# A change to a kernel

A Trainium2 kernel in raw Bass. Each change is traced through the code before it is run; then its result is given, and at the end why.

## The inputs

From the reference program:

~~~python
D_MODEL = 1024
BATCH = 1
SEQ = 256
DEPTH = 2
CTX_LEN = 256
GRID_W = 64
NORM_EPS = 1e-6
N_BRANCHES = 3
GLA_HEADS = 4
GLA_DK = D_MODEL // (2 * GLA_HEADS)
GLA_DV = D_MODEL // GLA_HEADS
GLA_QK = GLA_HEADS * GLA_DK
GLA_V = GLA_HEADS * GLA_DV
GLA_RANK = 16
GLA_TEMP = 16.0
GLA_CHUNK = 64
HEAD_DIM = 128
ATT_Q_HEADS = D_MODEL // HEAD_DIM
ATT_KV_HEADS = ATT_Q_HEADS // 4
ATT_GROUP = ATT_Q_HEADS // ATT_KV_HEADS
ATT_Q = ATT_Q_HEADS * HEAD_DIM
ATT_KV = ATT_KV_HEADS * HEAD_DIM
ROPE_THETA = 10000.0
Q_BLOCK = 128
LRU_WIDTH = D_MODEL
LRU_BLOCKS = 8
LRU_BW = LRU_WIDTH // LRU_BLOCKS
LRU_C = 8.0
LRU_CONV = 4
LRU_CONV_LEFT = 2
D_FF = 2816
FFN_CONV = 3
FFN_CONV_LEFT = 1
IN_SPLITS = (GLA_QK, GLA_QK, GLA_V, GLA_V, GLA_RANK, GLA_RANK,
             ATT_Q, ATT_KV, ATT_KV, LRU_WIDTH, LRU_WIDTH, N_BRANCHES * D_MODEL)
D_IN = 2 * GLA_QK + 2 * GLA_V + 2 * GLA_RANK + ATT_Q + 2 * ATT_KV + 2 * LRU_WIDTH + N_BRANCHES * D_MODEL
~~~

The reference program's inputs, by name, type and shape:

~~~text
x: float32 [1, 256, 1024]
c: float32 [1, 1024]
ctx: float32 [1, 256, 1024]
c_ctx: float32 [1024]
w_ada: float32 [2, 1024, 6144]
b_ada: float32 [2, 6144]
norm_gains: float32 [2, 4, 1024]
w_in: float32 [2, 1024, 9760]
gla_w_decay: float32 [2, 2, 16, 512]
gla_b_decay: float32 [2, 2, 512]
gla_norm_g: float32 [2, 1024]
att_q_norm_g: float32 [2, 128]
att_k_norm_g: float32 [2, 128]
lru_conv_w: float32 [2, 4, 1024]
lru_conv_b: float32 [2, 1024]
lru_w_gates: float32 [2, 2, 2, 8, 128, 128]
lru_b_gates: float32 [2, 2, 2, 1024]
lru_lambda: float32 [2, 2, 1024]
w_branch: float32 [2, 3, 1024, 1024]
w_out: float32 [2, 1024, 1024]
ffn_w_up: float32 [2, 1024, 5632]
ffn_conv_w: float32 [2, 3, 5632]
ffn_conv_b: float32 [2, 5632]
ffn_w_down: float32 [2, 2816, 1024]
~~~

## The kernel

This version passes the check below. Parts that the changes do not touch are left out, as marked.

~~~python
from contextlib import ExitStack
import numpy as np
import concourse.bass as bass
from concourse import mybir
F32 = mybir.dt.float32
F32R = mybir.dt.float32r
I32 = mybir.dt.int32
ALU = mybir.AluOpType
ACT = mybir.ActivationFunctionType
AX_X = mybir.AxisListType.X
P = 128
D_MODEL, SEQ, CTX, DEPTH, GRID_W = 1024, 256, 256, 2, 64
TOK = CTX + SEQ
KT = D_MODEL // P
EPS = 1e-6
HEADS, DK, DV, RANK, TEMP, CHUNK = 4, 128, 256, 16, 16.0, 64
NCH = TOK // CHUNK
AQ, AKV, HD = 8, 2, 128
BLOCKS = 8
D_FF = 2816
FT = D_FF // P
UK, UC = 4, 256
RAW, HI, LEAD = 7, 3, 2
PCOLS = {}
_at = 0
for _n, _w in (("b_ada", 48), ("gains", 32), ("b_dec", 8), ("g_gla", 8), ("g_qk", 4), ("cw", 32), ("cb", 8),
               ("b_gate", 32), ("lam", 16), ("fw", 3 * 2 * FT), ("fb", 2 * FT)):
    PCOLS[_n] = (_at, _at + _w)
    _at += _w
NPAR = _at
CONSTS, READY = 15, 4
LN_EXP = "natural_log_exp_and_others"
DOWN_UNITS = -(-FT // UK)
DOWN_LAST = FT - UK * (DOWN_UNITS - 1)
LRP = 32
AK, AC = 2, 512
ADA_SUM = KT // AK
# ... lines 38 to 56 stand in the diff
        elif (_n, _i - 1) not in FIRST_PAIRS:
            UNIT += [(_l, _n, _i, _h, _q) for _h in range(UNITS_OF(_n))]
NU = len(UNIT)
for _u, (_, _, _, _, _q) in enumerate(UNIT):
    PAIR_UNIT.setdefault(_q, _u)
    LAST_UNIT[_q] = _u
NQ = len(PAIR_UNIT)
def first_unit(l, name, i=0):
    return PAIR_UNIT[PAIR_AT[l, name, i]]
# ... lines 66 to 69 left out
def ada_edges():
    lru, y, up, down = (first_unit(0, n) for n in ("g0", "y", "up", "down"))
# ... lines 72 to 77 left out
RING, RING_W, RING_A = [], {}, {}
# ... lines 79 to 86 left out
class Chain:
    def __init__(self, eng, sem):
        self.eng, self.sem, self.k = eng, sem, 0
    def link(self, ins):
        ins.then_inc(self.sem, 1)
        self.k += 1
        self.eng.wait_ge(self.sem, self.k)
def build(nc, xt, cvec, crow, weights, w_ada, w_ada_rows, w_gate, w_lr, w_dec, params, rope, out):
    with ExitStack() as ctx:
        def sb(name, shape, dt=F32):
            return ctx.enter_context(nc.sbuf_tensor(name, shape, dt))
        def sem(name):
            return ctx.enter_context(nc.semaphore(name))
        ident = sb("ident", [P, P])
        ones = sb("ones", [P, P])
        keep = sb("keep", [P, 2, P])
        par = sb("par", [P, DEPTH, NPAR])
# ... lines 104 to 107 left out
        gmod = sb("gmod", [P, DEPTH, 4, KT, 2])
        hbias = sb("hbias", [P, 32])
        sp = sb("sp", [P, 3, 16])
        ssum = sb("ssum", [P, TOK])
        g_end = sb("g_end", [P, 2, NCH])
        one, eps = sb("one", [P, 1]), sb("eps", [P, 1])
        gstat = sb("gstat", [P, 2, TOK // P])
# ... lines 115 to 122 left out
        def at(name, slot, shape, dt=F32, extra=0):
            size = 4 * int(np.prod(shape[1:]))
            assert slot * SLOT + extra + size <= slots * SLOT, (name, slot, size, slots)
            return nc.alloc_sbuf_tensor_at(name, shape, dt, offset=base + slot * SLOT + extra)
        def tiles(name, slot, n, dt=F32):
            return at(name, slot, [P, n, TOK], dt)
        X, H, WR, WH, M = 0, 8, 24, 24 + 2 * RAW, 24 + 2 * RAW + 2 * HI
        x = tiles("x", X, KT)
        hh, hl = tiles("hh", H, KT, F32R), tiles("hl", H + KT, KT, F32R)
        y2, sq = tiles("y2", H, KT), tiles("sq", H + KT, KT)
# ... lines 133 to 135 left out
        C = M + 51
# ... lines 137 to 146 left out
        gqk = at("gqk", M, [P, HEADS, 2, TOK])
# ... lines 148 to 167 left out
        mixed = tiles("mixed", M + 8, KT)
# ... lines 169 to 172 left out
        mh, ml = tiles("mh", M, KT, F32R), tiles("ml", M + 36, KT, F32R)
        SCRATCH = {"out": ((M + 20, M + 22, M + 24), (M + 26, M + 28, M + 30), (H + 8, H + 10, H + 12), M + 32, M + 33),
                   "down": ((H + 8, H + 10, H + 12), (H + 14, M + 44, M + 46), (H + 14, M + 44, M + 46), M + 48, M + 49)}
        sums_of = {n: [[tiles(f"{n}_{what}{i}", s_, 2) for what, s_ in zip(("squares", "scaled_squares", "cross"), v[i])]
# ... lines 177 to 182 stand in the diff
        ps = ctx.enter_context(nc.psum_tensor("ps", [P, 8, 512], F32))
        PAIR = [ps[:, 0:2], ps[:, 2:4]]
        PAIR_OUT = [ps[:, 4:6], ps[:, 6:8]]
        KEEP = keep[:].bitcast(I32)
        MOD = [mod[:, l] for l in range(DEPTH)]
        s_in = [sem(f"x_loaded{j}") for j in range(4)]
        s_cin, s_par, s_rope = sem("cond_loaded"), sem("params_loaded"), sem("rope_loaded")
# ... lines 190 to 200 left out
        s_sq, s_stat, s_r1, s_r2 = sem("squares_made"), sem("stat_done"), sem("root_made"), sem("next_root_made")
        s_sqp, s_xy, s_acc = sem("scaled_squares_made"), sem("cross_made"), sem("sums_added")
        s_cs, s_bs, s_S = sem("scaled_squares_summed"), sem("cross_summed"), sem("next_sum_made")
        s_ym, s_gain = sem("branch_scaled"), sem("gains_made")
        s_nt, s_hhi, s_hf, s_h = sem("scaled_made"), sem("h_hi_made"), sem("h_full_made"), sem("h_made")
        s_x = sem("x_updated")
# ... lines 207 to 215 left out
        s_prod, s_mix, s_evh, s_b = sem("product_made"), sem("mixed_made"), sem("split_hi_made"), sem("split_pairs_made")
# ... lines 217 to 224 left out
        s_lz, s_ltz, s_lt = sem("lru_logits_done"), sem("lru_logits_taken"), sem("lru_exps_made")
        s_lin, s_ls, s_lh = sem("lru_inputs_made"), sem("lru_sqrt_made"), sem("lru_h_made")
        s_c_act, s_c_dve = sem("act_chain"), sem("dve_chain")
# ... lines 228 to 238 stand in the diff
            return [s for s in range(2) if (s + 1) * CTX > c0]
        def prod_count(l, name, i):
            return 26 * l + {"y": 0, "up": 4}[name] + i + 1
        def split_count(l, name, i):
            return 34 * l + {"r": 0, "y": 4, "b2": 8, "up": 12}[name] + i + 1
# ... lines 244 to 247 left out
        def wait_pair_taken(eng, l, name, i):
            q = PAIR_AT[l, name, i]
            eng.wait_ge(taken[q % 2], q // 2 + 1)
        def wait_pair_used(eng, q):
            eng.wait_ge(s_used, LAST_UNIT[q] + 1)
        CHUNK_ORDER = [list(range(NCH)), [3, 2, 1, 0, 7, 6, 5, 4]]
        HSCALE = HD ** -0.5
# ... lines 255 to 257 left out
        def att_from(l, t):
            return 0 if t < AKV else c0_of(l)
        def att_items(l):
            ng = len(segs_of(c0_of(l)))
            return (0 if l == 0 else 16), [(h, g) for h in range(AQ) for g in range(2 - ng, 2)]
# ... lines 263 to 268 stand in the diff
        @block.sync
        def _(sp_):
            for j in range(2):
                sp_.dma_start(x[:, 2 * j:2 * j + 2], xt[:, 2 * j:2 * j + 2]).then_inc(s_in[j], 16)
            for n, (kind, v) in enumerate(RING):
# ... lines 274 to 277 left out
                if n >= RAW:
                    prev, pv = RING[n - RAW]
                    sp_.wait_ge(s_used if prev == "w" else s_adat, pv + 1)
                if kind == "w":
# ... lines 282 to 291 stand in the diff
        def _(pool):
            pool.dma_start(cin[:], cvec).then_inc(s_cin, 16)
            pool.dma_start(par[:], params).then_inc(s_par, 16)
            nc.gpsimd.memset(ident[:], 0.0).then_inc(s_const, 1)
# ... lines 296 to 347 left out
        def _(act):
            chain = Chain(act, s_c_act)
            link = chain.link
            A_ = nc.scalar.activation
            def hi(u):
                wait_raw(act, RING_W[u])
                if u >= HI:
                    act.wait_ge(s_used, u - HI + 1)
                A_(whi[u % HI][:], wraw[RING_W[u] % RAW][:], ACT.Copy).then_inc(s_hi, 1)
# ... lines 357 to 370 left out
            def branch(l, name, i, f):
                dst, norm = (mixed, 1) if name == "out" else (y2, 3)
                for s in segs_of(c0_of(l)):
                    c = slice(s * CTX, (s + 1) * CTX)
# ... lines 375 to 380 stand in the diff
                if name in ("b0", "b1", "b2"):
                    return
                wait_pair_used(act, q)
                if name == "gqk":
                    A_(gqk[:, i, 0, c0:], pair_[:, 0, c0:], ACT.Copy)
                    A_(gqk[:, i, 1, :], pair_[:, 1, :], ACT.Copy).then_inc(done, 1)
# ... lines 387 to 389 left out
                elif name == "akv" and i == 0:
                    A_(ak[:], pair_, ACT.Copy).then_inc(done, 1)
                elif name == "akv":
                    A_(av[:], pair_.rearrange("p a (b c) -> p (a b) c", c=256), ACT.Copy).then_inc(done, 1)
                elif name == "aq":
                    A_(aq[:, 2 * i:2 * i + 2, c0:], pair_[:, :, c0:], ACT.Copy).then_inc(done, 1)
                elif name == "lx":
                    for f in range(2):
                        t = 2 * i + f
                        ins = A_(xc[:, t], pair_[:, f], ACT.Identity, scale=pcol(l, "cw")[:, 2 * KT + t:2 * KT + t + 1],
                                 bias=pcol(l, "cb")[:, t:t + 1])
                    ins.then_inc(s_eva, 1)
                elif name == "r":
                    A_(pair_[:, :, c0:], pair_[:, :, c0:], ACT.Silu).then_inc(s_rs, 1)
                    if i < len(segs_of(c0)):
                        act.preload_act_table_set(LN_EXP)
                elif name == "y":
                    ev_free(l, name, i)
                    A_(ev[:, :, c0:], pair_[:, :, c0:], ACT.Gelu_apprx_tanh).then_inc(done, 1)
                elif name in ("g0", "g1", "g2"):
                    ev_free(l, name, i)
                    A_(ev[:, :, c0:], pair_[:, :, c0:], ACT.Tanh, scale=0.5).then_inc(done, 1)
                elif name in ("out", "down"):
                    m = 2 * l + (name == "down")
                    squares, scaled_squares, _ = sums_of[name][min(i, 1)]
                    act.wait_ge(s_gain, 4 * l + (1 if name == "out" else 3) + 1)
                    branch(l, name, i, 0)
                    branch(l, name, i, 1).then_inc(s_yt, 1)
# ... lines 418 to 426 stand in the diff
                        act.wait_ge(s_b, split_count(l, "up", i - 2))
                    for f in range(2):
                        t = 2 * i + f
                        ins = A_(fa[j][:, f, c0:], pair_[:, f, c0:], ACT.Identity,
                                 scale=pcol(l, "fw")[:, t + 2 * FT:t + 2 * FT + 1], bias=pcol(l, "fb")[:, t:t + 1])
                    ins.then_inc(s_eva, 1)
            def evac_second(q):
                l, name, i, _, _ = UNIT[PAIR_UNIT[q]]
                c0, two = c0_of(l), slice(2 * i, 2 * i + 2)
                if name == "y":
                    act.wait_ge(s_prod, prod_count(l, "y", i))
                    A_(bh[:, two, c0:], xc[:, two, c0:], ACT.Copy).then_inc(s_evh, 1)
                elif name == "b2":
                    act.wait_ge(s_mix, mix_count(l, "b2", i))
                    A_(mh[:, two, c0:], mixed[:, two, c0:], ACT.Copy, scale=0.5).then_inc(s_evh, 1)
                elif name == "up":
                    j = i % 2
                    wait_pair_taken(act, l, "up", i)
# ... lines 445 to 455 left out
            def root(dst, src, done):
                link(A_(dst, src, ACT.Ln, scale=1.0 / D_MODEL, bias=eps[:]))
                A_(dst, dst, ACT.Exp, scale=-0.5).then_inc(done, 1)
            def make_h(l, n, src, c0):
                shift, gain, u0 = (3, 2, first_unit(l, "up")) if n % 2 else (0, 0, first_unit(l, "gqk"))
                for k in range(KT):
                    act.wait_ge(s_gain, 4 * l + gain + 1) if n else act.wait_ge(s_c_gain, 1 + k // 2)
                    act.wait_ge(s_nt, KT * n + k + 1)
                    for dst, done in ((hh, s_hhi), (src, s_hf)):
                        for s in segs_of(c0):
                            c = slice(s * CTX, (s + 1) * CTX)
                            ins = A_(dst[:, k, c], src[:, k, c], ACT.Identity, scale=gmod[:, l, gain, k, s:s + 1],
                                     bias=MOD[l][:, 8 * shift + k, s:s + 1])
                        ins.then_inc(done, 1)
                    if k in ((2, 4) if n else (4, 5)):
# ... lines 471 to 477 stand in the diff
                    act.wait_ge(s_acc, 2 * m + 2)
# ... lines 479 to 499 stand in the diff
                load_first(act, k, 1)
            act.wait_ge(s_cin, 16)
# ... lines 502 to 504 left out
            for l in range(DEPTH):
                c0, segs = c0_of(l), segs_of(c0_of(l))
                def softplus():
# ... lines 508 to 510 left out
                    A_(sp[:, 1], pcol(l, "lam"), ACT.Relu, scale=-1.0).then_inc(s_sp, 1)
                if l == 0:
                    for j in range(2):
                        act.wait_ge(s_in[j], 16)
                        A_(sq[:, 2 * j:2 * j + 2], x[:, 2 * j:2 * j + 2], ACT.Square).then_inc(s_sq, 1)
# ... lines 516 to 545 left out
                def out_squares(h):
                    act.wait_ge(s_o, h + HEADS * l + 1)
                    for t in range(t_first, TOK // P):
                        ins = A_(go[:, t], ps[:, 4 + t // 2, DV * (t % 2):DV * (t % 2 + 1)], ACT.Square,
                                 accum_out=gstat[:, 0, t:t + 1])
# ... lines 551 to 685 left out
                    if a - 1 in LRU_AT:
                        lru_exps(LRU_AT.index(a - 1))
                for u in range(first_unit(l, "y", 1), first_unit(l, "up")):
# ... lines 689 to 701 stand in the diff
            link = chain.link
            V = nc.vector
            def lo(u):
                dve.wait_ge(s_hi, u + 1)
                s = RING_W[u] % RAW
                V.tensor_tensor(wlo[s][:], wraw[s][:], whi[u % HI][:].bitcast(F32), ALU.subtract).then_inc(s_lo, 1)
# ... lines 708 to 711 left out
            def take_mod(k):
# ... lines 713 to 716 left out
                V.tensor_tensor(mod[:, 0, t:t + 2, :], msum[:, 0:2],
                                pcol(0, "b_ada")[:, t:t + 2, None].broadcast_to([P, 2, 2]), ALU.add).then_inc(s_ada, 1)
            def ada_tile(j):
# ... lines 720 to 727 left out
                for s, dst in enumerate((products[:], w[:]) if inside else (PAIR_OUT[0], PAIR_OUT[1])):
                    ins = V.scalar_tensor_tensor(dst, w[:], 1.0, cond[:, s], ALU.mult, ALU.mult,
                                                 accum_out=mod[:, layer, t, s:s + 1])
# ... lines 731 to 748 left out
            def evac_first(q):
                l, name, i, _, _ = UNIT[PAIR_UNIT[q]]
                c0, pair_, done, two = c0_of(l), PAIR[q % 2], taken[q % 2], slice(2 * i, 2 * i + 2)
# ... lines 752 to 767 left out
                elif name in ("b0", "b1", "b2"):
                    wait_pair_used(dve, q)
                    wait_pair_taken(dve, l, "g" + name[1], i)
                    dst = mixed[:, two, c0:] if name == "b1" else ev[:, :, c0:]
                    V.scalar_tensor_tensor(dst, ev[:, :, c0:], 1.0, pair_[:, :, c0:], ALU.add, ALU.mult).then_inc(done, 1)
                    if name != "b1":
                        wait_pair_taken(dve, l, name, i)
                        V.tensor_tensor(mixed[:, two, c0:], mixed[:, two, c0:], ev[:, :, c0:], ALU.add).then_inc(s_mix, 1)
                elif name == "up":
                    j = i % 2
                    dve.wait_ge(s_eva, centre_count(l, "up", i))
                    for k, sh in ((0, -1), (2, 1)):
                        for f in range(2):
                            t = 2 * i + f
                            ins = shifted(fa[j][:, f], pair_[:, f], sh, k, "fw", l, 2 * FT * k + t, c0)
                        if k == 0:
                            link(ins)
# ... lines 785 to 803 stand in the diff
                    elif j == 1:
                        dve.wait_ge(s_sqp, 4 * m + i + 1)
                    else:
                        dve.wait_ge(s_xy, 4 * m + i + 1)
                    ins = V.tensor_tensor(a, a, v, ALU.add)
                if i == 1:
# ... lines 810 to 816 stand in the diff
            def evac_second(q):
                l, name, i, _, _ = UNIT[PAIR_UNIT[q]]
                c0, two = c0_of(l), slice(2 * i, 2 * i + 2)
                if name == "y":
                    dve.wait_ge(s_evh, split_count(l, name, i))
                    V.tensor_tensor(bl[:, two, c0:], xc[:, two, c0:], bh[:, two, c0:].bitcast(F32), ALU.subtract).then_inc(s_b, 1)
                elif name == "b2":
                    dve.wait_ge(s_evh, split_count(l, "b2", i))
                    V.scalar_tensor_tensor(ml[:, two, c0:], mixed[:, two, c0:], 0.5, mh[:, two, c0:].bitcast(F32),
                                           ALU.mult, ALU.subtract).then_inc(s_b, 1)
                elif name == "up":
                    j = i % 2
                    dve.wait_ge(s_fs, FT * l + i + 1)
                    V.tensor_tensor(fa[j][:, 1, c0:], fs[j][:, 0, c0:], fa[j][:, 1, c0:], ALU.mult).then_inc(s_prod, 1)
                    dve.wait_ge(s_evh, split_count(l, "up", i))
                    V.tensor_tensor(fl[:, i, c0:], fa[j][:, 1, c0:], fh[:, i, c0:].bitcast(F32), ALU.subtract)\
                        .then_inc(s_b, 1)
# ... lines 834 to 843 left out
            def scaled_tile(n, k, src, c0, root_):
                dve.wait_ge(s_r2, n + 1)
                if n:
                    dve.wait_ge(s_x, KT * (n - 1) + k + 1)
                V.tensor_tensor(src[:, k, c0:], x[:, k, c0:], root_[:, c0:], ALU.mult).then_inc(s_nt, 1)
            def low_tile(n, k, src, c0):
                dve.wait_ge(s_hf, KT * n + k + 1)
                V.tensor_tensor(hl[:, k, c0:], src[:, k, c0:], hh[:, k, c0:].bitcast(F32), ALU.subtract).then_inc(s_h, 1)
            def branch_tile(m, k, src, name, c0):
                V.tensor_tensor(src[:, k, c0:], src[:, k, c0:], root1[name][:, c0:], ALU.mult).then_inc(s_ym, 1)
            def residual_tile(m, k, src, c0):
                dve.wait_ge(s_ym, KT * m + k + 1)
                V.tensor_tensor(x[:, k, c0:], x[:, k, c0:], src[:, k, c0:], ALU.add).then_inc(s_x, 1)
            def boundary(l, name):
                m, c0, q = 2 * l + (name == "down"), c0_of(l), PAIR_AT[l, name, 3]
                u0 = LAST_UNIT[q] + 1
                src, dst = (mixed, mixed) if name == "out" else (y2, nt0)
                def add_first_tile(j, ready_, count):
                    v = sums_of[name][0][j][:, 0, c0:]
# ... lines 863 to 880 stand in the diff
                dve.wait_ge(s_yt, 4 * m + 4)
                cross(l, name, 6, 7, sums_of[name][2][2]).then_inc(s_tadd, 1)
                add_first_tile(0, s_tsq, 2 * m + 1)
                add_first_tile(1, s_tsq, 2 * m + 2)
                add_first_tile(2, s_tadd, 2 * m + 1).then_inc(s_tadd, 1)
                lo(LATE[m])
                wait_pair_taken(dve, l, name, 3)
                cross(l, name, 7, 8, sums_of[name][2][2]).then_inc(s_xy, 1)
                dve.wait_ge(s_r1, m + 1)
# ... lines 890 to 894 left out
                V.tensor_tensor(ssum[:, c0:], w, ssum[:, c0:], ALU.add).then_inc(s_S, 1)
                for k in range(KT + 1):
                    if k < KT:
                        branch_tile(m, k, src, name, c0)
                        residual_tile(m, k, src, c0)
                        scaled_tile(n, k, dst, h0, root2[name])
                    if k:
# ... lines 902 to 907 stand in the diff
            V.memset(csil32[:], 0.0).then_inc(s_ready, 1)
            link(V.memset(scanmask[:], 1.0))
            link(V.memset(scanmask[:, :, 0:1], 0.0))
# ... lines 911 to 914 left out
            for j in (2, 3):
                two = slice(2 * j, 2 * j + 2)
                dve.wait_ge(s_in[j], 16)
                V.tensor_tensor(sq[:, two], x[:, two], x[:, two], ALU.mult).then_inc(s_xs, 1)
            dve.wait_ge(s_sq, 2)
            V.tensor_tensor(sq[:, 0:2], sq[:, 0:2], sq[:, 2:4], ALU.add).then_inc(s_xs, 1)
            dve.wait_ge(s_par, 16)
            for l in range(DEPTH):
# ... lines 923 to 935 left out
                        scaled_tile(0, k, nt0, 0, root2["down"])
# ... lines 937 to 1198 left out
                def r_lo(i):
                    two = slice(2 * i, 2 * i + 2)
                    dve.wait_ge(s_evh, split_count(l, "r", i))
                    V.tensor_tensor(bl[:, two, c0:], gqk[:, i, :, c0:], bh[:, two, c0:].bitcast(F32), ALU.subtract)\
                        .then_inc(s_b, 1)
                u3, r_at = first_unit(l, "g1"), first_unit(l, "g0")
                for a in range(LRU_PAIRS + 1):
# ... lines 1206 to 1213 left out
                        r_lo(2)
                        r_lo(3)
                    if a - 1 in LRU_AT:
# ... lines 1217 to 1222 stand in the diff
                        dve.wait_ge(s_ada, SUBS + 2)
                        gains(0, 1).then_inc(s_gain, 1)
                    if l == 0 and u == first_unit(0, "out", 1):
# ... lines 1226 to 1232 stand in the diff
                        gains(0, 3).then_inc(s_gain, 1)
                    if l == 0 and u == ADA_FFN[-1]:
# ... lines 1235 to 1241 stand in the diff
            def ada_round(k, r):
                for j in range(4):
                    ins = mm(ps[32 * j:32 * j + 32, 5 + 2 * (k % 2), 0:SUB], csil32[:, 4 * r + j, :], ada_first[k][:, r, j, :],
                             start=r == 0, stop=r == 1, tile_position=(0, 32 * j))
                ins.then_inc(s_round, 1)
            def ada_pick(k):
                pe.wait_ge(s_rowc, k + 1)
                pe.wait_ge(s_ada, k) if k else None
                for f in range(SUB // P):
                    ins = nc.tensor.transpose(ps[:, 4, f * P:(f + 1) * P], ada_rows[:, f * P:(f + 1) * P], ident[:])
                ins.then_inc(s_red, 1)
# ... lines 1253 to 1259 stand in the diff
                if name == "b1":
                    n0, items = att_items(l)
                    pe.wait_ge(s_alo, n0 + len(items) // 2 * (h + 1))
                elif name == "b0":
                    pe.wait_ge(s_b, split_count(l, "r", 2 * h + 1))
                elif name == "b2":
                    pe.wait_ge(s_b, split_count(l, "y", 2 * h + 1))
                elif name == "out":
# ... lines 1268 to 1273 stand in the diff
                s, dst = RING_W[u] % RAW, PAIR[q % 2]
                nk = DOWN_LAST if name == "down" and h == m - 1 else UK
                x_hi, x_lo = operands(name)
                if k == 0:
                    if h == 0 and q >= 2:
                        pe.wait_ge(taken[j], q // 2)
                    pe.wait_ge(s_hi, u + 1)
                    ready(l, name, i, h)
                if k == 4:
                    pe.wait_ge(s_lo, u + 1)
                w = whi[u % HI] if k < 4 else wlo[s]
                if name == "gv" or (name, i) == ("akv", 1):
                    rows = (k,) if k < 4 else (2 * k - 8, 2 * k - 7)
                    for r in rows:
                        for x_ in ((x_hi, x_lo) if k < 4 else (x_hi,)):
                            for kk in range(nk):
                                first = h == 0 and k < 4 and kk == 0 and x_ is x_hi and r % 2 == 0
                                ins = mm(dst[:, r // 2, 256 * (r % 2):256 * (r % 2 + 1)],
# ... lines 1292 to 1297 stand in the diff
                    both = name == "lx" or name == "akv" or (name == "gqk" and r == 1)
                    c = 0 if both else c0
# ... lines 1300 to 1306 stand in the diff
            def parts(u, a, b):
                for k in range(a, b):
                    part(u + k // 6, k % 6)
            def tile_part(u, kk, n, steps):
                l, name, i, h, q = UNIT[u]
                c0, dst, s, k = c0_of(l), PAIR[q % 2], RING_W[u] % RAW, UK * h + kk
# ... lines 1313 to 1318 left out
                for part in steps:
                    w, x_ = ((whi[u % HI], hh), (whi[u % HI], hl), (wlo[s], hh))[part]
# ... lines 1321 to 1324 left out
                    for r in range(2):
                        c = 0 if name == "gqk" and r == 1 else c0
                        ins = mm(dst[:, r, c:], w[:, kk, r * P:(r + 1) * P], x_[:, k, c:], start=k == 0 and part == 0,
# ... lines 1328 to 1333 stand in the diff
                ada_round(k, 1)
            def low_rank(l):
                pe.wait_ge(s_lrw, 16 * (l + 1))
# ... lines 1337 to 1343 left out
            def first_pairs(u, n):
# ... lines 1345 to 1349 left out
                    ada_pick(2)
                step(0, (0,))
# ... lines 1352 to 1357 stand in the diff
                        ada_pick(kk + 3)
                    if n == 0 and kk == 3:
# ... lines 1360 to 1363 left out
                    if n == 0 and kk == 1:
                        ada_pick(4)
                if n == 0:
# ... lines 1367 to 1372 stand in the diff
                    if n == 0 and s == 0:
                        ada_pick(7)
# ... lines 1375 to 1381 stand in the diff
                ready_, n, done = ((s_sq, 2 + m + 1, s_stat), (s_sqp, 4 * m + 4, s_cs), (s_xy, 4 * m + 4, s_bs))[j]
                pe.wait_ge(ready_, n)
# ... lines 1384 to 1401 stand in the diff
                c0, segs = c0_of(l), segs_of(c0_of(l))
                if l == 0:
                    for _ in range(5):
# ... lines 1405 to 1615 left out
                u3 = first_unit(l, "g1")
                for a in range(LRU_PAIRS):
                    parts(u3 + 2 * a, 0, 12)
# ... lines 1619 to 1634 stand in the diff
        w = np.concatenate([w, np.zeros((P * k_tiles - w.shape[0], w.shape[1]), w.dtype)])
    got = []
    for cols in order:
# ... lines 1638 to 1643 stand in the diff
    q0, k0, v0, r0, lr0 = 0, 512, 1024, 2048, 3072
    aq0, ak0, lx0, y0, gate0 = 3104, 4128, 4640, 5664, 6688
    tile = lambda base, t: np.arange(base + P * t, base + P * (t + 1))
    weights, w_ada, w_gate, w_lr = [], [], [], []
    for l in range(DEPTH):
# ... lines 1649 to 1651 left out
        def branches(n):
            return units(g["w_branch"][l, n], pair(0)[:4])
        parts = {
            "gqk": units(w_in, [np.concatenate([tile(q0, h), tile(k0, h)]) for h in range(HEADS)]),
            "gv": units(w_in, pair(v0)[:4]), "r": units(w_in, pair(r0)[:4]), "aq": units(w_in, pair(aq0)[:4]),
            "akv": units(w_in, pair(ak0)[:2]), "lx": units(w_in, pair(lx0)[:4]), "y": units(w_in, pair(y0)[:4]),
            "g0": gates(0), "g1": gates(1), "g2": gates(2), "b0": branches(0), "b1": branches(1), "b2": branches(2),
# ... lines 1659 to 1664 stand in the diff
            weights.append(parts[name][u:u + 1])
        if l == 0:
            for s in range(SUBS):
# ... lines 1668 to 1707 left out
def kernel(**inputs):
# ... lines 1709 to 1711 left out
    arrays, args = {}, []
    for name, a in lay_out(inputs).items():
# ... lines 1714 to 1721 stand in the diff
~~~

## The check

Each version is built for the chip and then run in the instruction-level simulator with its race detector on. The run must end, and the outputs must be finite and agree with the reference within bounds. A version can fail by a data race, a semaphore race, a deadlock, NaN or inf, wrong values, a read of memory that it has not written, or a refusal by the build. The simulator fills memory that was never written with NaN and refuses most reads of bytes that still belong to an earlier tile.

## Change 1, to the kernel above

~~~diff
--- before.py
+++ after.py
@@ -38,19 +38,21 @@
 ADA_CHUNKS = DEPTH * 6 * D_MODEL // AC
 ADA_UNITS = 6 * D_MODEL // AC * ADA_SUM
 def UNITS_OF(name):
-    return DOWN_UNITS if name == "down" else 2
+    return {"down": DOWN_UNITS, "last": FT // 2}.get(name, 2)
 PAIR_ORDER = ([("gqk", 0), ("gqk", 1), ("gv", 0), ("gqk", 2), ("gv", 1), ("gqk", 3), ("gv", 2), ("akv", 0), ("gv", 3),
                ("akv", 1)] + [("aq", i) for i in range(4)] + [(n, i) for n in ("lx", "r") for i in range(4)]
               + [(n, i) for i in range(4) for n in ("g1", "b1")]
               + [(n, i) for i in range(4) for n in ("g0", "b0")] + [("y", i) for i in range(4)]
               + [(n, i) for i in range(4) for n in ("g2", "b2")] + [("out", i) for i in range(4)]
-              + [("up", i) for i in range(FT)] + [("down", i) for i in range(4)])
+              + [("up", i) for i in range(FT)])
+def pairs_of(l):
+    return PAIR_ORDER + ([("down", i) for i in range(4)] if l < DEPTH - 1 else [("last", i) for i in range(2)])
 FIRST_PAIRS = (("gqk", 0), ("up", 0))
 UNIT, PAIR_UNIT, LAST_UNIT, PAIR_AT = [], {}, {}, {}
 for _l in range(DEPTH):
-    for _n, _i in PAIR_ORDER:
+    for _n, _i in pairs_of(_l):
         PAIR_AT[_l, _n, _i] = len(PAIR_AT)
-    for _n, _i in PAIR_ORDER:
+    for _n, _i in pairs_of(_l):
         _q = PAIR_AT[_l, _n, _i]
         if (_n, _i) in FIRST_PAIRS:
             UNIT += [(_l, _n, _i + _p, _h, _q + _p) for _h in range(2) for _p in range(2)]
@@ -177,6 +179,10 @@
                        for i in range(3)] for n, v in SCRATCH.items()}
         root1 = {n: at(f"{n}_root", v[3], [P, TOK]) for n, v in SCRATCH.items()}
         root2 = {n: at(f"{n}_next_root", v[4], [P, TOK]) for n, v in SCRATCH.items()}
+        diag = at("diag", M + 44, [P, D_MODEL])
+        gain_row = at("gain_row", C + 1, [P, 2, TOK])
+        row_gained, row_out = (at(n, H + 4 * i, [P, 2, 2, TOK]) for i, n in enumerate(("row_gained", "row_out")))
+        row_squares = at("row_squares", H + 8, [P, 2, 2, TOK])
         fh, fl = tiles("fh", M, FT, F32R), tiles("fl", M + FT, FT, F32R)
         fa = [tiles(f"fa{i}", M + 2 * FT + 2 * i, 2) for i in range(2)]
         fs = [tiles(f"fs{i}", M + 2 * FT + 4 + i, 1) for i in range(2)]
@@ -228,11 +234,15 @@
         s_out = sem("out_stored")
         s_half, s_xs, s_yt = sem("first_tile_of_last_pair"), sem("x_squares_added"), sem("branch_tiles_made")
         s_tsq, s_tadd = sem("first_tile_squares"), sem("first_tile_added")
+        s_diag, s_row, s_rowed = sem("gain_diagonals_made"), sem("gain_rows_done"), sem("gain_rows_copied")
+        s_fin = sem("out_rows_made")
         s_c_gain, s_S0 = sem("first_gains_made"), sem("first_sum_copied")
         block = ctx.enter_context(nc.Block())
         def pcol(l, name):
             a, b = PCOLS[name]
             return par[:, l, a:b]
+        def layer_end(l):
+            return first_unit(l + 1, "gqk") if l < DEPTH - 1 else NU
         def c0_of(l):
             return 0 if l < DEPTH - 1 else CTX
         def segs_of(c0):
@@ -263,6 +273,7 @@
         def turn(eng, dst, src, done):
             for b in range(4):
                 eng.dma_start(dst[32 * b:32 * b + 32], src[32 * (b ^ 1):32 * (b ^ 1) + 32, :, CTX:]).then_inc(done, 16)
+        ROW_ORDER = [(r, d) for r in range(2) for d in range(2)]
         LATE = [first_unit(l, n) + 1 for l in range(DEPTH) for n in ("gqk", "up")][1:]
         def load_first(eng, k, r):
             eng.dma_start(ada_first[k][:, r], w_ada[2 * k + r]).then_inc(ada_full[k], 16)
@@ -282,10 +293,10 @@
                     sp_.dma_start(wraw[s][:], weights[v]).then_inc(raw_full[s], 16)
                 else:
                     sp_.dma_start(wada[s][:], w_ada_rows[v]).then_inc(raw_full[s], 16)
-            for k in range(0, KT, 2):
-                sp_.wait_ge(s_x, KT * (2 * DEPTH - 1) + k + 2)
-                sp_.dma_start(out[:, k:k + 2], x[:, k:k + 2, CTX:TOK]).then_inc(s_out, 16)
-            sp_.wait_ge(s_out, 16 * KT // 2)
+            for j, (r, d) in enumerate(ROW_ORDER):
+                sp_.wait_ge(s_fin, j + 1)
+                sp_.dma_start(out[:, r, d], row_out[:, r, d]).then_inc(s_out, 16)
+            sp_.wait_ge(s_out, 16 * len(ROW_ORDER))
         def wait_raw(eng, n):
             eng.wait_ge(raw_full[n % RAW], 16 * (n // RAW + 1))
         @block.gpsimd
@@ -375,6 +386,20 @@
                     ins = A_(dst[:, 2 * i + f, c], PAIR[PAIR_AT[l, name, i] % 2][:, f, c], ACT.Copy,
                              scale=gmod[:, l, norm, 2 * i + f, s:s + 1])
                 return ins
+            def row_square(d, r, pair_):
+                j = 2 * d + r
+                link(A_(row_squares[:, d, r], pair_[:, r], ACT.Square, accum_out=gstat[:, 0, j:j + 1]))
+            def row_roots():
+                q = PAIR_AT[DEPTH - 1, "last", 1]
+                for r in range(2):
+                    if r == 0:
+                        act.wait_ge(s_half, 2 * DEPTH)
+                    else:
+                        wait_pair_used(act, q)
+                    row_square(1, r, PAIR[q % 2])
+                    link(A_(gstat[:, 1, 2 + r:3 + r], gstat[:, 0, 2 + r:3 + r], ACT.Ln, scale=1.0 / D_MODEL,
+                            bias=gstat[:, 1, r:r + 1]))
+                    A_(gstat[:, 1, 2 + r:3 + r], gstat[:, 1, 2 + r:3 + r], ACT.Exp, scale=-0.5).then_inc(s_r1, 1)
             def evac_first(q):
                 l, name, i, _, _ = UNIT[PAIR_UNIT[q]]
                 c0, pair_, done = c0_of(l), PAIR[q % 2], taken[q % 2]
@@ -418,9 +443,13 @@
                     if i == 2:
                         act.wait_ge(s_acc, 2 * m + 1)
                     A_(squares[:, :, c0:], pair_[:, :, c0:], ACT.Square).then_inc(done, 1)
-                    if m < 2 * DEPTH - 1:
-                        act.wait_ge(s_yt, 4 * m + i + 1)
-                        A_(scaled_squares[:, :, c0:], (mixed if name == "out" else y2)[:, 2 * i:2 * i + 2, c0:], ACT.Square)                            .then_inc(s_sqp, 1)
+                    act.wait_ge(s_yt, 4 * m + i + 1)
+                    A_(scaled_squares[:, :, c0:], (mixed if name == "out" else y2)[:, 2 * i:2 * i + 2, c0:], ACT.Square)\
+                        .then_inc(s_sqp, 1)
+                elif name == "last":
+                    for r in range(2):
+                        row_square(0, r, pair_)
+                    link(A_(gstat[:, 1, 0:2], gstat[:, 0, 0:2], ACT.Identity, scale=1.0 / D_MODEL, bias=eps[:]))
                 elif name == "up":
                     j = i % 2
                     if i >= 2:
@@ -471,7 +500,7 @@
                         hi(u0 + (1 + k // 2 if n else k - 2))
             def boundary(l, name):
                 m, c0, q = 2 * l + (name == "down"), c0_of(l), PAIR_AT[l, name, 3]
-                last, pair_ = m == 2 * DEPTH - 1, PAIR[q % 2]
+                pair_ = PAIR[q % 2]
                 squares, scaled_squares, _ = sums_of[name][2]
                 branches = (mixed if name == "out" else y2)[:, 6:8, c0:]
                 if name == "down":
@@ -479,21 +508,18 @@
                 act.wait_ge(s_half, m + 1)
                 A_(squares[:, 0, c0:], pair_[:, 0, c0:], ACT.Square).then_inc(s_tsq, 1)
                 branch(l, name, 3, 0).then_inc(s_yt, 1)
-                if not last:
-                    act.wait_ge(s_yt, 4 * m + 4)
-                    A_(scaled_squares[:, 0, c0:], branches[:, 0], ACT.Square).then_inc(s_tsq, 1)
-                    hi(LATE[m])
+                act.wait_ge(s_yt, 4 * m + 4)
+                A_(scaled_squares[:, 0, c0:], branches[:, 0], ACT.Square).then_inc(s_tsq, 1)
+                hi(LATE[m])
                 wait_pair_used(act, q)
                 A_(squares[:, 1, c0:], pair_[:, 1, c0:], ACT.Square).then_inc(s_sq, 1)
                 branch(l, name, 3, 1).then_inc(taken[q % 2], 1)
-                if not last:
-                    wait_pair_taken(act, l, name, 3)
-                    A_(scaled_squares[:, 1, c0:], branches[:, 1], ACT.Square).then_inc(s_sqp, 1)
+                wait_pair_taken(act, l, name, 3)
+                A_(scaled_squares[:, 1, c0:], branches[:, 1], ACT.Square).then_inc(s_sqp, 1)
                 act.wait_ge(s_stat, m + 2)
                 root(root1[name][:, c0:], ps[:, 6, c0:], s_r1)
-                if not last:
-                    act.wait_ge(s_S, m + 1)
-                    root(root2[name][:, c0:], ssum[:, c0:], s_r2)
+                act.wait_ge(s_S, m + 1)
+                root(root2[name][:, c0:], ssum[:, c0:], s_r2)
             for j in (2, 3):
                 act.dma_start(x[:, 2 * j:2 * j + 2], xt[:, 2 * j:2 * j + 2]).then_inc(s_in[j], 16)
             for k in range(2):
@@ -689,13 +715,16 @@
                     if u == first_unit(l, "out") + 1:
                         act.preload_act_table_set(LN_EXP)
                     edge(u)
+                    if l == DEPTH - 1 and u == first_unit(l, "g2"):
+                        act.wait_ge(s_row, 1)
+                        A_(gain_row[:], ps[:, 4:6], ACT.Copy).then_inc(s_rowed, 1)
                 boundary(l, "out")
                 make_h(l, 2 * l + 1, mixed, c0)
-                for u in range(first_unit(l, "up") + 2, first_unit(l, "down", 3) + DOWN_UNITS):
-                    if u == first_unit(l, "down") + 1:
+                for u in range(first_unit(l, "up") + 2, layer_end(l)):
+                    if u == LAST_UNIT[PAIR_AT[l, "up", FT - 1]] + 2:
                         act.preload_act_table_set(LN_EXP)
                     edge(u)
-            boundary(DEPTH - 1, "down")
+            row_roots()
         @block.vector
         def _(dve):
             chain = Chain(dve, s_c_dve)
@@ -785,19 +814,23 @@
                     ins.then_inc(done, 1)
                 elif name in ("out", "down") and i < 3:
                     gather_sums(l, name, i)
+                elif name == "last":
+                    wait_pair_used(dve, q)
+                    dve.wait_ge(s_rowed, 1)
+                    V.tensor_tensor(row_gained[:, 0], pair_, gain_row[:, 0, None].broadcast_to([P, 2, TOK]), ALU.mult)\
+                        .then_inc(s_ym, 1)
             def cross(l, name, t0, t1, dst):
                 c0, src = c0_of(l), mixed if name == "out" else y2
                 return V.tensor_tensor(dst[:, t0 % 2:(t1 - 1) % 2 + 1, c0:], x[:, t0:t1, c0:], src[:, t0:t1, c0:], ALU.mult)
             def gather_sums(l, name, i):
-                m, c0, last = 2 * l + (name == "down"), c0_of(l), 2 * l + (name == "down") == 2 * DEPTH - 1
-                if not last:
-                    dve.wait_ge(s_yt, 4 * m + i + 1)
-                    if i == 2:
-                        dve.wait_ge(s_acc, 2 * m + 1)
-                    cross(l, name, 2 * i, 2 * i + 2, sums_of[name][min(i, 1)][2]).then_inc(s_xy, 1)
+                m, c0 = 2 * l + (name == "down"), c0_of(l)
+                dve.wait_ge(s_yt, 4 * m + i + 1)
+                if i == 2:
+                    dve.wait_ge(s_acc, 2 * m + 1)
+                cross(l, name, 2 * i, 2 * i + 2, sums_of[name][min(i, 1)][2]).then_inc(s_xy, 1)
                 if i == 0:
                     return
-                for j in ((0,) if last else (2, 0, 1)):
+                for j in (2, 0, 1):
                     a, v = (sums_of[name][t][j][:, :, c0:] for t in range(2))
                     if j == 0:
                         wait_pair_taken(dve, l, name, i)
@@ -810,7 +843,7 @@
                     ins.then_inc(s_acc, 1)
                     return
                 link(ins)
-                for j in range(1 if last else 3):
+                for j in range(3):
                     a = sums_of[name][0][j]
                     ins = V.tensor_tensor(a[:, 0, c0:], a[:, 0, c0:], a[:, 1, c0:], ALU.add)
                 ins.then_inc(s_acc, 1)
@@ -863,18 +896,6 @@
                     dve.wait_ge(ready_, count)
                     return V.tensor_tensor(v, v, sums_of[name][2][j][:, 0, c0:], ALU.add)
                 dve.wait_ge(s_acc, 2 * m + 2)
-                if m == 2 * DEPTH - 1:
-                    add_first_tile(0, s_tsq, 2 * m + 1).then_inc(s_tadd, 1)
-                    dve.wait_ge(s_r1, m + 1)
-                    for k in range(0, KT, 2):
-                        two = src[:, k:k + 2, c0:]
-                        if k == KT - 2:
-                            wait_pair_taken(dve, l, name, 3)
-                        V.tensor_tensor(two, two, root1[name][:, None, c0:].broadcast_to([P, 2, TOK - c0]), ALU.mult)\
-                            .then_inc(s_ym, 2)
-                        dve.wait_ge(s_ym, KT * m + k + 2)
-                        V.tensor_tensor(x[:, k:k + 2, c0:], x[:, k:k + 2, c0:], two, ALU.add).then_inc(s_x, 2)
-                    return
                 n, root_ = m + 1, root1[name][:, c0:]
                 h0 = c0_of(l) if name == "out" else 0
                 w = sums_of[name][0][0][:, 1, c0:]
@@ -902,6 +923,23 @@
                         low_tile(n, k - 1, dst, h0)
                         if k - 1 == 2 or k - 1 == 4:
                             lo(u0 + 1 + (k - 1) // 2)
+            def gain_diagonals(l):
+                for k in range(KT):
+                    ins = V.tensor_scalar(diag[:, P * k:P * (k + 1)], ident[:], gmod[:, l, 3, k, 1:2], None, ALU.mult)
+                ins.then_inc(s_diag, 1)
+            def out_rows():
+                q = PAIR_AT[DEPTH - 1, "last", 1]
+                for r in range(2):
+                    if r == 0:
+                        dve.wait_ge(s_half, 2 * DEPTH)
+                    else:
+                        wait_pair_used(dve, q)
+                    V.tensor_tensor(row_gained[:, 1, r], PAIR[q % 2][:, r], gain_row[:, 1], ALU.mult).then_inc(s_ym, 1)
+                    dve.wait_ge(s_ym, KT * (2 * DEPTH - 1) + 2 + r)
+                    dve.wait_ge(s_r1, 2 * DEPTH + r)
+                    for d in range(2):
+                        V.scalar_tensor_tensor(row_out[:, r, d], row_gained[:, d, r], gstat[:, 1, 2 + r:3 + r], ps[:, 4 + 2 * r + d],
+                                               ALU.mult, ALU.add).then_inc(s_fin, 1)
             V.memset(ones[:], 1.0).then_inc(s_ready, 1)
             V.memset(one[:], 1.0).then_inc(s_ready, 1)
             V.memset(eps[:], EPS).then_inc(s_ready, 1)
@@ -1217,6 +1255,8 @@
                         lru_in(LRU_AT.index(a - 1))
                     if a - 2 in LRU_AT:
                         lru_h(LRU_AT.index(a - 2))
+                if l == DEPTH - 1:
+                    gain_diagonals(l)
                 for u in range(first_unit(l, "y", 1), first_unit(l, "up")):
                     edge(u)
                     if l == 0 and u == first_unit(0, "g2", 3):
@@ -1226,7 +1266,7 @@
                         dve.wait_ge(s_ada, SUBS + 6)
                         gains(0, 2).then_inc(s_gain, 1)
                 boundary(l, "out")
-                for u in range(first_unit(l, "up") + 2, first_unit(l, "down", 3) + DOWN_UNITS):
+                for u in range(first_unit(l, "up") + 2, layer_end(l)):
                     edge(u)
                     if l == 0 and u == first_unit(0, "up", 8):
                         dve.wait_ge(s_ada, SUBS + 8)
@@ -1235,7 +1275,7 @@
                         dve.wait_ge(s_ada, SUBS + ADA_CHUNKS - ADA_FIRST)
                         for n in range(4):
                             gains(1, n).then_inc(s_gain, 1)
-            boundary(DEPTH - 1, "down")
+            out_rows()
         @block.tensor
         def _(pe):
             mm = nc.tensor.matmul
@@ -1253,7 +1293,7 @@
             def operands(name):
                 if name in ("b0", "b1", "b2"):
                     return bh, bl
-                return {"out": (mh, ml), "down": (fh, fl)}.get(name, (hh, hl))
+                return {"out": (mh, ml), "down": (fh, fl), "last": (fh, fl)}.get(name, (hh, hl))
             def ready(l, name, i, h):
                 if i:
                     return
@@ -1268,6 +1308,8 @@
                     pe.wait_ge(s_b, split_count(l, "b2", 2 * h + 1))
                 elif name == "down":
                     pe.wait_ge(s_b, split_count(l, "up", min(UK * (h + 1), FT) - 1))
+                elif name == "last":
+                    pe.wait_ge(s_b, split_count(l, "up", 2 * h + 1))
             def part(u, k):
                 l, name, i, h, q = UNIT[u]
                 j, m, c0 = q % 2, UNITS_OF(name), c0_of(l)
@@ -1292,6 +1334,13 @@
                                          x_[:, UK * h + kk, r * P:(r + 1) * P], w[:, kk, :], start=first,
                                          stop=h == m - 1 and k >= 4 and kk == nk - 1 and r % 2 == 1,
                                          skip_group_check=True)
+                elif name == "last":
+                    r = k // 2 if k < 4 else k - 4
+                    x_ = x_lo if k in (1, 3) else x_hi
+                    wide = w[:].rearrange("p (a b) c -> p a (b c)", a=2)
+                    for kk in range(2):
+                        ins = mm(dst[:, r], x_[:, 2 * h + kk, c0 + r * P:c0 + (r + 1) * P], wide[:, kk],
+                                 start=h == 0 and k in (0, 2) and kk == 0, stop=h == m - 1 and k >= 4 and kk == 1)
                 else:
                     r = k // 2 if k < 4 else k - 4
                     x_ = x_lo if k in (1, 3) else x_hi
@@ -1300,7 +1349,7 @@
                     for kk in range(nk):
                         ins = mm(dst[:, r, c:], w[:, kk, r * P:(r + 1) * P], x_[:, UK * h + kk, c:],
                                  start=h == 0 and k in (0, 2) and kk == 0, stop=h == m - 1 and k >= 4 and kk == nk - 1)
-                if k == 4 and name in ("out", "down") and i == 3 and h == m - 1:
+                if k == 4 and (name, i) in (("out", 3), ("down", 3), ("last", 1)) and h == m - 1:
                     ins.then_inc(s_half, 1)
                 if k == 5:
                     ins.then_inc(s_used, 1)
@@ -1328,6 +1377,13 @@
                                  stop=k == KT - 1 and part == 2)
                 if kk == UK - 1 and 2 in steps:
                     ins.then_inc(s_used, 1)
+            def turn_rows(n, k):
+                if n < 2 * DEPTH - 1:
+                    return
+                pe.wait_ge(s_x, KT * (n - 1) + k + 1)
+                for r in range(2):
+                    c = CTX + r * P
+                    nc.tensor.transpose(ps[:, 4 + 2 * r + k // 4, P * (k % 4):P * (k % 4 + 1)], x[:, k, c:c + P], ident[:])
             def first_rounds(k):
                 pe.wait_ge(ada_full[k], 32)
                 ada_round(k, 0)
@@ -1352,6 +1408,7 @@
                 for kk in range(UK):
                     if n == 0 and kk in (0, 2):
                         first_rounds(kk + 3)
+                    turn_rows(n, kk)
                     if kk + 1 < UK:
                         step(kk + 1, (0,))
                     if n == 0 and kk in (0, 2):
@@ -1367,6 +1424,8 @@
                     ada_pick(6)
                     first_rounds(7)
                 for s, (p, kk) in enumerate(((0, 0), (0, 1), (1, 0), (0, 2), (1, 1), (0, 3), (1, 2), (1, 3))):
+                    if p == 0:
+                        turn_rows(n, UK + kk)
                     tile_part(u + 2 + p, kk, n, (0, 1, 2))
                     if n % 2 == 0 and s == 5:
                         low_rank(n // 2)
@@ -1375,7 +1434,7 @@
             SUM_BANKS = ((6, 0), (7, 1), (5, 2))
             def early_sum(l, name, bank, j):
                 m, c0 = 2 * l + (name == "down"), c0_of(l)
-                pe.wait_ge(s_tadd, 2 * m + (1 if m == 2 * DEPTH - 1 else 2))
+                pe.wait_ge(s_tadd, 2 * m + 2)
                 mm(ps[:, bank, c0:], ones[:], sums_of[name][0][j][:, 0, c0:], start=True, stop=False)
             def last_sum(l, name, bank, j):
                 m, c0 = 2 * l + (name == "down"), c0_of(l)
@@ -1384,18 +1443,23 @@
                 mm(ps[:, bank, c0:], ones[:], sums_of[name][2][j][:, 1, c0:], start=False, stop=True).then_inc(done, 1)
             def last_pair(l, name):
                 u = LAST_UNIT[PAIR_AT[l, name, 3]]
-                banks = SUM_BANKS[:1 if 2 * l + (name == "down") == 2 * DEPTH - 1 else 3]
                 steps = [(v, k) for ks in ((0, 1, 4), (2, 3, 5)) for v in (u - 1, u) for k in ks]
                 for v, k in steps:
                     part(v, k)
                 pe.wait_ge(s_adat, len(ADA_MIX) if (l, name) == (0, "out") else len(ADA_TILE))
-                for bank, j in banks:
+                if l == DEPTH - 1:
+                    pe.wait_ge(s_rowed, 1)
+                for bank, j in SUM_BANKS:
                     early_sum(l, name, bank, j)
                     last_sum(l, name, bank, j)
-                if len(banks) == 3:
-                    pe.wait_ge(s_par, 16)
-                    for _ in range(5 if c0_of(l) == 0 else 3):
-                        mm(ps[:, 4, :], ones[:], par[:].rearrange("p l n -> p (l n)")[:, 0:512], start=True, stop=True)
+                pe.wait_ge(s_par, 16)
+                for _ in range(5 if c0_of(l) == 0 else 3):
+                    mm(ps[:, 4, :], ones[:], par[:].rearrange("p l n -> p (l n)")[:, 0:512], start=True, stop=True)
+            def gain_rows():
+                pe.wait_ge(s_diag, 1)
+                for j in range(2):
+                    ins = mm(ps[:, 4 + j], ones[:], diag[:, TOK * j:TOK * (j + 1)], start=True, stop=True)
+                ins.then_inc(s_row, 1)
             pe.wait_ge(s_ready, READY)
             pe.wait_ge(s_const, CONSTS)
             for l in range(DEPTH):
@@ -1619,16 +1683,25 @@
                     if a in LRU_AT:
                         lru_gates(LRU_AT.index(a))
                 pe.wait_ge(s_ltz, 2 * BLOCKS * (l + 1))
-                parts(first_unit(l, "y"), 0, 48)
+                parts(first_unit(l, "y"), 0, 24)
+                if l == DEPTH - 1:
+                    gain_rows()
+                parts(first_unit(l, "y"), 24, 48)
                 parts(first_unit(l, "g2"), 0, 96)
                 parts(first_unit(l, "out"), 0, 36)
                 last_pair(l, "out")
                 u = first_unit(l, "up")
                 first_pairs(u, 2 * l + 1)
                 parts(u + 4, 0, 6 * (2 * FT - 4))
-                u = first_unit(l, "down")
-                parts(u, 0, 6 * (4 * DOWN_UNITS - 2))
-                last_pair(l, "down")
+                if l < DEPTH - 1:
+                    parts(first_unit(l, "down"), 0, 6 * (4 * DOWN_UNITS - 2))
+                    last_pair(l, "down")
+            u = first_unit(DEPTH - 1, "last")
+            parts(u, 0, 6 * (NU - u - HI))
+            for ks in ((0, 1, 4), (2, 3, 5)):
+                for v in range(NU - HI, NU):
+                    for k in ks:
+                        part(v, k)
 def units(w, order):
     k_tiles = -(-w.shape[0] // (P * UK)) * UK
     if w.shape[0] < P * k_tiles:
@@ -1638,6 +1711,9 @@
         v = w[:, cols].reshape(k_tiles // UK, UK, P, UC).transpose(0, 2, 1, 3)
         got.append(v)
     return np.concatenate(got)
+def wide_units(w):
+    v = w.reshape(-1, 2, P, D_MODEL // TOK, TOK).transpose(3, 0, 2, 1, 4)
+    return v.reshape(-1, P, UK, UC)
 def lay_out(inputs):
     g = {k: np.asarray(v) for k, v in inputs.items()}
     pair = lambda base: [np.arange(base + UC * i, base + UC * (i + 1)) for i in range(1000)]
@@ -1659,6 +1735,7 @@
             "out": units(g["w_out"][l], pair(0)[:4]),
             "up": units(g["ffn_w_up"][l], [np.concatenate([tile(0, t), tile(D_FF, t)]) for t in range(FT)]),
             "down": units(g["ffn_w_down"][l], pair(0)[:4]),
+            "last": wide_units(g["ffn_w_down"][l]),
         }
         for _, name, i, h, _ in (v for v in UNIT if v[0] == l):
             u = UNITS_OF(name) * i + h
@@ -1714,8 +1791,8 @@
         a = np.ascontiguousarray(a)
         arrays[f"in_{name}"] = a
         args.append(nc.dram_tensor(f"in_{name}", a.shape, mybir.dt.from_np(a.dtype), kind="ExternalInput").ap())
-    args.append(nc.dram_tensor("out_x", (P, KT, SEQ), F32, kind="ExternalOutput").ap())
+    args.append(nc.dram_tensor("out_x", (P, 2, 2, TOK), F32, kind="ExternalOutput").ap())
     build(nc, *args)
     r = _run(nc, [arrays], core_ids=[0])
     got = np.asarray(r.results[0]["out_x"])
-    return np.ascontiguousarray(got.transpose(2, 1, 0)).reshape(1, SEQ, D_MODEL)
+    return np.ascontiguousarray(got.transpose(1, 0, 2, 3)).reshape(1, SEQ, D_MODEL)
~~~

### Trace

1. The hunks in order.
 - Tables: `UNITS_OF("last")` = 11; layer 1 ends in two "last" pairs instead of four "down" pairs.
 - New tiles: `diag` (M+44, 4 KiB), `gain_row` (C+1, 4 KiB), `row_gained` (H..H+3), `row_out` (H+4..7), `row_squares` (H+8..11).
 - New semaphores `s_diag`, `s_row`, `s_rowed`, `s_fin`; helper `layer_end`; `ROW_ORDER`.
 - SP: four stores from `row_out` after `s_fin`.
 - ACT: `row_square`, `row_roots`, a "last" branch, the m=3 cases removed, a copy of banks 4-5 to `gain_row`, moved loop ends.
 - DVE: a "last" branch, m=3 cases removed, `gain_diagonals`, `out_rows`.
 - PE: "last" in `operands`, `ready` and `part`; `turn_rows`; `gain_rows`; simpler sums; a final loop over three units.
 - Host: `wide_units`, output shape (P,2,2,512), final transpose.

2. Pair numbers. `PAIR_ORDER` has 10+4+8+8+8+4+8+4+22 = 76 entries. Layer 0 has 80 pairs, so last 0 is q=156 (banks 0,1) and last 1 is q=157 (banks 2,3). At h=0 PE waits `taken[j]` at `q // 2` = 78, met by 78 earlier pairs of each parity. Neither last pair increments `taken`, and no later pair waits for it.

3. Weights. `w.reshape(-1, 2, P, 2, 512).transpose(3, 0, 2, 1, 4)` gives [half, unit, p, k-tile, 512]. Unit 11*i+h therefore holds k-tiles 2h, 2h+1 and columns 512i..512i+511. `wide` views [P,4,256] as [P,2,512], the same bytes. The matmul has 128 stationary columns and 512 fp32 output columns, exactly one bank. k-tile 2*10+1=21 is the last of 22.

4. Flags. For r=0 the terms are k=0 (hi·hi), 1 (x low), 4 (w low); for r=1, k=2,3,5. Start is at h=0, k=0 or 2; stop at h=10, k=4 or 5. The final loop runs (0,1,4) over NU-3..NU-1, then (2,3,5), so `s_half` fires with bank 2 complete. Could three live units starve `whi`? `HI` is 3; `hi(NU-1)` needs `s_used` ≥ NU-3, which `parts(u, 0, 6 * (NU - u - HI))` supplies. `edge` itself is left out.

5. Readiness. `split_count(1, "up", 2 * h + 1)` ends at i=21, the last split of "up". Preload: `LAST_UNIT[up 21] + 2` equals the old `first_unit(down) + 1`.

6. Semaphore counts. `s_half` gets 1 (out), 2 (down), 3 (out), 4 (last), and both waits use `2 * DEPTH` = 4. `s_ym` is 24 after m=2; last 0 makes 25, `out_rows` makes 26 and 27; its waits are 26 and 27. `s_r1` is 3, then 4 and 5; its waits are 4 and 5. `s_fin` reaches 4 in `ROW_ORDER` order. `s_out` waits for 64, the total of all four stores. No miscount.

7. Gains. `diag` column 128k+c holds gmod at partition c, tile k, segment 1, and zeros elsewhere, so ones.T @ diag puts the gains on every row. Index 3 is the one `branch` uses for "down". PE waits `s_diag`. Could banks 4-5 still be read by the LRU gates? PE first passes `pe.wait_ge(s_ltz, 2 * BLOCKS * (l + 1))`. ACT waits `s_row`, copies and raises `s_rowed`; `last_pair` waits `s_rowed` before its sums touch bank 5 and dummy matmuls touch bank 4.
 The other tenants of M+44 in that phase, and of C+1, are in left-out lines. Among printed tiles `fa0` takes M+44, after ACT has passed `s_row`; `fs` ends at M+49, below `gain_row` at M+52.

8. Did DVE order its old gmod write with `gain_diagonals`? `gains(1, 3)` ran in layer 0, and many `link` waits on later DVE work lie between. `ident` was finished before PE passed `s_const`, which precedes every PE result that DVE has waited for.

9. `turn_rows`, n=3. k=0 waits `s_x` ≥ 17, k=7 waits 24; m=2 raises 17..24. It writes banks 4..7. Is bank 6 still read by ACT's `root`? The residual comes after DVE's `dve.wait_ge(s_r1, m + 1)`, so that read is done. DVE's own sum work precedes the first residual too. Each bank takes four transposes. No accumulation group is open in banks 4..7.
 Can PE deadlock? DVE at k=6 comes after `lo(u0+3)`, which needs `hi(u0+3)` and so u0 used; u0 finishes in the first kk loop, before `turn_rows(n, 6)`. Closed.

10. H region. `row_gained[:, 0]`, `row_squares` and `row_out` overwrite `hh` and `hl`. Both engines wait for pair 156 used, which follows every "up" matmul; the Trainium skill's TensorE page states that matmuls complete in program order. Closed.

11. Arithmetic. last 0 gives sums j=0,1, and `Identity` forms sum/1024+eps. `row_roots` does Ln(sum/1024 + that) and Exp with scale -0.5, each behind `link`. The final operation multiplies `row_gained` by the root and adds bank 4+2r+d, the transposed x. It has one PSUM tensor input and an SBUF pointer scalar, which is legal. The host transpose gives token 128r+p, column 512d+c.

12. PSUM sharing. For last 0, ACT's `row_square(0, r, pair_)` and DVE's product with `gain_row` both read banks 0 and 1, each after `wait_pair_used` and with no order between them. `row_roots` and `out_rows` do the same on banks 2 and 3. Do these reads race? Nobody writes those banks then: PE is on banks 2-3 while 0-1 are read, and on bank 3 while bank 2 is read. Values are not in conflict as a data race of a write with a read. However, the Trainium skill's PSUM page says two engines reading one bank and quadrant at once collide on hardware. This is the one real exposure, and it stays open: whether the detector reports read against read is not shown in the lines.

13. Removed blocks. The `last` arms for m=3 go together with their waits on `s_tadd` and `s_tsq`; `boundary` now runs only for m=0..2, where `2 * m + 2` is the former value. No orphan wait remains.

14. Weighing. Counts, flags, layouts and lifetimes close in the printed lines. The riskiest new write is `turn_rows` into banks 4..7, closed by the `s_x` wait behind `s_r1`. The unordered ACT and DVE reads of one bank are the main threat, as a bank conflict; the hidden tenants of M+44 and C+1 come next. With no write involved in the shared reads, a pass is the more likely forecast.

Verdict before the run: it passes the check (chance of passing: 62 in 100).

### Result

The version failed with a data race.

~~~text
PsumBankConflict: PSUM bank conflict (core 0): DVE READ(ps) and the earlier Activation READ(ps) both use PSUM bank 0, partitions 0-31, and nothing orders them: the earlier instruction is Activation instruction #1254 and engine DVE is only synchronized with Activation instructions through #1253.
Prior Instruction I-3903 : ACT Activation wait:S[w_unit_used]>=339 out=[dt.float32@row_squares_162_set:[[2048, 128], [1, 512]], dt.float32@gstat_set:[[8, 128], [1, 1]]] in=[dt.float32@ps_set:[[4096, 128], [1, 512]], 0, 1, 0] func=ActivationFunctionType.Square  update:S[act_chain]++1
Current Instruction I-7384 : DVE TensorTensor wait:S[gain_rows_copied]>=1 out=[dt.float32@row_gained_160_set:[[2048, 128], [1, 1024]]] in=[dt.float32@ps_set:[[4096, 128], [1, 1024]], dt.float32@gain_row_159_set:[[1024, 128], [0, 2], [1, 512]]] op=AluOpType.mult  update:S[branch_scaled]++1
~~~

## Trying a fix

Step 12 left this open. Activation #1254, I-3903, is `row_square(0, 0, pair_)` after `w_unit_used` 339; DVE's I-7384 is the `gain_row` product, synchronized only through #1253. Both read bank 0. Banks 2 and 3 have the same gap. DVE must wait for ACT's squares.

~~~diff
--- before.py
+++ after.py
@@ -450,5 +450,6 @@
                     for r in range(2):
                         row_square(0, r, pair_)
-                    link(A_(gstat[:, 1, 0:2], gstat[:, 0, 0:2], ACT.Identity, scale=1.0 / D_MODEL, bias=eps[:]))
+                    A_(gstat[:, 1, 0:2], gstat[:, 0, 0:2], ACT.Identity, scale=1.0 / D_MODEL, bias=eps[:]).then_inc(done, 1)
+                    wait_pair_taken(act, l, name, i)
                 elif name == "up":
                     j = i % 2
@@ -816,5 +817,5 @@
                     gather_sums(l, name, i)
                 elif name == "last":
-                    wait_pair_used(dve, q)
+                    wait_pair_taken(dve, l, name, i)
                     dve.wait_ge(s_rowed, 1)
                     V.tensor_tensor(row_gained[:, 0], pair_, gain_row[:, 0, None].broadcast_to([P, 2, TOK]), ALU.mult)\
@@ -935,7 +936,7 @@
                     else:
                         wait_pair_used(dve, q)
+                    dve.wait_ge(s_r1, 2 * DEPTH + r)
                     V.tensor_tensor(row_gained[:, 1, r], PAIR[q % 2][:, r], gain_row[:, 1], ALU.mult).then_inc(s_ym, 1)
                     dve.wait_ge(s_ym, KT * (2 * DEPTH - 1) + 2 + r)
-                    dve.wait_ge(s_r1, 2 * DEPTH + r)
                     for d in range(2):
                         V.scalar_tensor_tensor(row_out[:, r, d], row_gained[:, d, r], gstat[:, 1, 2 + r:3 + r], ps[:, 4 + 2 * r + d],
~~~

`Identity` follows both linked squares and raises `taken[0]` to 79, the count that `wait_pair_taken` asks for pair 156. That increment follows PE's wait for 78. For pair 157, `s_r1` at 4 and 5 follows each square, so DVE reads afterwards. ACT waits for nothing that DVE does after these waits in the printed lines, so a deadlock is unlikely. The tail behind the old fault has not been exercised; a hidden tenant or layout slip is the remaining risk. Chance of passing: 85 in 100.

The patched version passed the check.

The run confirms that ordering DVE's reads behind ACT's squares clears the fault on both bank pairs; the patched version was not run on a chip. It adds more order than needed: pair 156's product now also waits for `Identity`, and pair 157's products for `Ln` and `Exp`, so that overlap is given up. The forecast's "ACT waits for nothing that DVE does" holds for direct waits only: through PE, `row_roots` needs `s_lo`. Where DVE makes those `lo` calls relative to its new waits stands in `edge`, which is left out, so the freedom from deadlock rests on the run.

## Why change 1 failed

The deciding rule is on the Trainium skill's PSUM page: two engines must not access one bank and quadrant together, reads against reads included. A wait for the same matmul gives two readers no order between themselves, and `s_rowed` marks only ACT's earlier copy into `gain_row`.

A chip would be harmed where the reads overlap, which the shared release makes likely (not run). The page measured ScalarE-read with VectorE-read raising `PSUM_COLLISION`, with wrong data in colliding reads.

In the kernel before the change, the printed "down" path has ACT alone read the pair from PSUM. DVE works on the SBUF copies in `y2` and the sums.

The trace in hindsight. Step 12 found the exact pair and cited the page, then left it open with "whether the detector reports read against read is not shown in the lines". Step 14 turned that into "With no write involved in the shared reads, a pass is the more likely forecast". This assumed that a conflict needs a writer, against the page that step 12 had cited. The check's text lists a data race and does not name bank conflicts; the message shows that the detector reports one between two reads.

Step 12's "Values are not in conflict as a data race of a write with a read" gives no safety on a chip, where colliding readers mostly get wrong data. Its observation that PE writes other banks is correct but does not bear on ACT against DVE.

These recounted numbers hold: 76 and 80 pairs, q=156 and 157, `s_ym` 24 to 27, and `s_r1` 3 to 5. Step 12's second site, `row_roots` against `out_rows`, is a real instance of the same fault, and the patched version removes it.

To carry over. When a change makes a second engine read a PSUM bank straight after the same matmul semaphore as the first, look for a wait on the first engine's completed read. On trn2 unordered accesses by two engines to one bank and quadrant can collide, reads against reads included; either engine may go first.
